# A change to a kernel

A Trainium2 kernel in Tile for eight cores. Each change is traced through the code before it is run; then its result is given, and at the end why.

## The inputs

From the reference program:

~~~python
D_MODEL = 1024
BATCH = 1
SEQ = 1024
DEPTH = 1
CTX_LEN = 256
GRID_W = 64
HEAD_DIM = 64
BRANCH_WIDTH = 512
N_BRANCH = 3
A_HEADS = 8
A_KV_HEADS = 2
WINDOW = 128
B_HEADS = 8
B_KV_HEADS = 2
C_HEADS = 4
C_DK = 128
C_DV = 128
CHUNK = 64
BLOCK = 128
D_FF = 2816
CONV_W = 3
ROPE_THETA = 10000.0
AXIS_ROPE_DIM = HEAD_DIM // 2
N_MOD = 6
EPS = 1e-6
NEG_BIG = -1e30
PROJ_SIZES = (A_HEADS * HEAD_DIM, A_KV_HEADS * HEAD_DIM, A_KV_HEADS * HEAD_DIM,
              B_HEADS * HEAD_DIM, B_KV_HEADS * HEAD_DIM, B_KV_HEADS * HEAD_DIM,
              C_HEADS * C_DK, C_HEADS * C_DK, C_HEADS * C_DK, C_HEADS * C_DV, C_HEADS * C_DV,
              N_BRANCH * D_MODEL)
PROJ_WIDTH = sum(PROJ_SIZES)
kernel_name = 'hybrid_gated_swa_axial_hgrn2_dit'
_drawn_inputs = setup_float32
def setup_float32(seed: int = 0) -> dict:
    key = jax.random.key(0)
    ks = jax.random.split(key, 22)
    nrm = lambda k, shape, s: jax.random.normal(k, shape, jnp.float32) * s
    L = DEPTH
    return {
        'x': nrm(ks[0], (BATCH, SEQ, D_MODEL), 1.0),
        'c': nrm(ks[1], (BATCH, D_MODEL), 1.0),
        'ctx': nrm(ks[2], (BATCH, CTX_LEN, D_MODEL), 1.0),
        'c_ctx': nrm(ks[3], (D_MODEL,), 1.0),
        'w_mod': nrm(ks[4], (L, D_MODEL, N_MOD * D_MODEL), 0.5 * D_MODEL ** -0.5),
        'b_mod': nrm(ks[5], (L, N_MOD * D_MODEL), 0.02),
        'norm_mix': 1.0 + nrm(ks[6], (L, D_MODEL), 0.05),
        'norm_ffn': 1.0 + nrm(ks[7], (L, D_MODEL), 0.05),
        'w_in': nrm(ks[8], (L, D_MODEL, PROJ_WIDTH), D_MODEL ** -0.5),
        'sink_a': nrm(ks[9], (L, A_HEADS), 0.5),
        'qn_b': 1.0 + nrm(ks[10], (L, HEAD_DIM), 0.05),
        'kn_b': 1.0 + nrm(ks[11], (L, HEAD_DIM), 0.05),
        'lb_fwd': nrm(ks[12], (L, C_HEADS * C_DK), 1.0),
        'lb_bwd': nrm(ks[13], (L, C_HEADS * C_DK), 1.0),
        'gn_c': 1.0 + nrm(ks[14], (L, C_DV), 0.05),
        'w_branch': nrm(ks[15], (L, N_BRANCH, BRANCH_WIDTH, D_MODEL), BRANCH_WIDTH ** -0.5),
        'w_out': nrm(ks[16], (L, D_MODEL, D_MODEL), D_MODEL ** -0.5),
        'w_up': nrm(ks[17], (L, D_MODEL, 2 * D_FF), D_MODEL ** -0.5),
        'w_dw': nrm(ks[18], (L, CONV_W, 2 * D_FF), CONV_W ** -0.5),
        'b_dw': nrm(ks[19], (L, 2 * D_FF), 0.02),
        'w_down': nrm(ks[20], (L, D_FF, D_MODEL), D_FF ** -0.5),
        'norm_final': 1.0 + nrm(ks[21], (D_MODEL,), 0.05),
    }
def setup_float32(seed=0):
    import zlib
    import numpy as np
    out = dict(_drawn_inputs(seed))
    spreads = {}
    factors = {'ctx': 4.834,
     'b_mod': 2.888,
     'norm_mix': 6.753,
     'norm_ffn': 3.6,
     'sink_a': 8.0,
     'qn_b': 8.0,
     'kn_b': 8.0,
     'gn_c': 8.0,
     'b_dw': 22.115}
    for name, (base, spread) in spreads.items():
        noise = np.random.default_rng([zlib.crc32(name.encode()), seed]).standard_normal(out[name].shape)
        drawn = base * np.exp(spread * noise) if base else spread * noise
        out[name] = jnp.asarray(drawn.astype(out[name].dtype))
    for name, factor in factors.items():
        out[name] = (out[name] * factor).astype(out[name].dtype)
    return out
def setup_inputs():
    return {k: jnp.asarray(v).astype(jnp.bfloat16) for k, v in setup_float32(0).items()}
~~~

## The kernel

This version passes the check below. Parts that the changes do not touch are left out, as marked.

~~~python
import numpy as np
import ml_dtypes
from contextlib import ExitStack
from concourse import mybir
import concourse.bass as bass
BF = mybir.dt.bfloat16
F32 = mybir.dt.float32
I32 = mybir.dt.int32
U8 = mybir.dt.uint8
AF = mybir.ActivationFunctionType
OP = mybir.AluOpType
AX = mybir.AxisListType
G8 = [list(range(8))]
EPS = 1e-6
def input_shard_spec():
    ax = ("core_a", "core_b", "hbm")
    return {"x": (None, ax, None), "ctx": (None, ax, None)}
def _tables():
    p = np.arange(128)
    ident = (p[:, None] == p[None, :]).astype(np.float32)
    anti = (p[:, None] + p[None, :] == 127).astype(np.float32)
    ones = np.ones((128, 128), np.float32)
    cbf = np.concatenate([ident, anti, ones], 1).astype(ml_dtypes.bfloat16)
    j, t = p[:, None] % 32, np.arange(32)[None, :]
    lv = [(j == t).astype(np.float32)]
    B = 1
    while B < 32:
        m = ((j // (2 * B) == t // (2 * B)) & ((j // B) % 2 == 0)).astype(np.float32)
        lv.append(m[:, [i for i in range(32) if (i // B) % 2 == 1]])
        B *= 2
    masks = np.concatenate(lv, 1).astype(np.uint8)
    pos = np.arange(1024)
    inv = 10000.0 ** (-np.arange(0, 32, 2, dtype=np.float32) / 32)
    ang = np.concatenate([(pos // 64)[:, None] * inv, (pos % 64)[:, None] * inv], 1).astype(np.float32)
    cosd = np.repeat(np.cos(ang), 2, axis=1)
    sind = np.stack([-np.sin(ang), np.sin(ang)], -1).reshape(1024, 64)
    rope = np.concatenate([cosd, sind], 1).reshape(8, 128, 128).astype(np.float32)
    am = np.zeros((8, 128, 384), np.float32)
    q = np.arange(128)
    k = np.arange(384)
    band = np.abs((k[None, :] - 128) - q[:, None]) <= 128
    for s in range(8):
        kp = (s - 1) * 128 + k
        ok = band & (kp >= 0)[None, :] & (kp < 1024)[None, :]
        am[s] = np.where(ok, 0.0, -1e30)
    return cbf, masks, rope, am.astype(ml_dtypes.bfloat16)
def kernel(tc, ins, outs):
    with ExitStack() as es:
        _body(tc, ins, outs, es)
def _body(tc, ins, outs, es):
    nc = tc.nc
    T, SP = nc.tensor, nc.sync
    hold = [False]
    names = {"tensor_tensor", "tensor_scalar", "scalar_tensor_tensor", "tensor_copy", "activation", "reduce_max", "reduce_sum",
             "copy_predicated", "reciprocal", "memset", "tensor_tensor_scan"}
    class InOrder:
        def __init__(self, eng):
            self.eng = eng
        def __getattr__(self, n):
            f = getattr(self.eng, n)
            if n not in names:
                return f
            def g(*a, **k):
                i = f(*a, **k)
                return tc.keep_in_program_order(i) if hold[0] else i
            return g
    V, A, P = InOrder(nc.vector), InOrder(nc.scalar), InOrder(nc.gpsimd)
    act, tt, ts, stt = A.activation, V.tensor_tensor, V.tensor_scalar, V.scalar_tensor_tensor
    strict = [True]
    def pin(i):
        return tc.keep_in_program_order(i) if strict[0] else i
    def ptt(*a):
        return tc.keep_in_program_order(P.tensor_tensor(*a))
    def mm(*a, **k):
        return pin(T.matmul(*a, **k))
    def tr(*a):
        return pin(T.transpose(*a))
    def run(g, n=None):
        while n is None or n > 0:
            if next(g, 0) == 0:
                return
            n = None if n is None else n - 1
    cbf_np, masks_np, rope_np, am_np = _tables()
    d_cbf = nc.inline_tensor(cbf_np, name="d_cbf")
    d_masks = nc.inline_tensor(masks_np, name="d_masks")
    d_rope = nc.inline_tensor(rope_np, name="d_rope")
    d_am = nc.inline_tensor(am_np, name="d_am")
    cp = es.enter_context(tc.sbuf_pool(name="cp", bufs=1))
    wp = es.enter_context(tc.sbuf_pool(name="wp", bufs=8))
    tp = es.enter_context(tc.sbuf_pool(name="tp", bufs=2))
    ps = es.enter_context(tc.psum_pool(name="ps", bufs=4))
    pa = es.enter_context(tc.psum_pool(name="pa", bufs=2))
    def pst(shape, dt=F32):
        return ps.tile(shape, dt, name="mm")
    def psh(shape, dt=F32):
        return pa.tile(shape, dt, name="hg")
    slots = {"KT": "s0", "Sall": "s3", "qhp": "s3", "mg": "s3", "xo": "s3", "fB": "s18", "xm": "s19", "X0": "s18", "X1": "s0", "X3": "s5",
             "E": "s19", "dSl": "s19", "Rm": "s17", "mr": "s17", "pay": "s5", "tg": "s5", "mgb": "s6", "qf": "s6",
             "mT": "s7", "kh2": "s7", "h2": "s8", "kh0": "s8", "h2T": "s9", "sc": "s9", "kls": "s11", "ch": "s11", "ob0": "s11", "ob1": "s15",
             "osend": "s12", "payc": "s12", "xhT": "s13", "vct": "s30", "kcs": "s30", "Kp": "s31", "yc": "s31", "kc": "s32", "VAl": "s32", "kl": "s15", "Sb": "s14", "gc": "s13", "xh": "s18", "cx": "s3", "junk0": "s14", "junk": "s14", "gfin": "s22",
             "qT0": "s20", "qT1": "s21", "kh1": "s22", "kh3": "s23"}
    def sb(shape, dt, name):
        return cp.tile(shape, dt, name=name, tag="t" + slots.get(name, "_" + name))
    KT = sb([128, 10, 4, 192], BF, "KT")
    VV = sb([128, 10, 4, 65], BF, "VV")
    payt = sb([128, 2304], F32, "pay")
    payF = payt[:, 0:1280].rearrange("p (d f) -> p d f", d=8)
    payQV = payt[:, 1280:2304].rearrange("p (d f) -> p d f", d=8)
    pqv = payt[:, 1280:2304].bitcast(BF).rearrange("p (d f) -> p d f", d=8)
    payc = sb([32, 8, 128], BF, "payc")
    Rmt = sb([128, 2304], F32, "Rm")
    Rf = Rmt[:, 0:1280].rearrange("p (d f) -> p d f", d=8)
    Rqv32 = Rmt[:, 1280:2304].rearrange("p (d f) -> p d f", d=8)
    Rqv = Rmt[:, 1280:2304].bitcast(BF).rearrange("p (d f) -> p d f", d=8)
    qv, vv = Rqv[:, :, 0:128], Rqv[:, :, 128:256]
    Fl = Rf[:, :, 0:128]
    Rc = sb([32, 8, 128], BF, "Rc")
    kvdst = [KT[0:64, 1:9].rearrange("p r a b -> p r (a b)"), VV[:, 1:9].rearrange("p r a b -> p r (a b)")]
    mod_g = sb([128, 8, 4], F32, "mod_g")
    mod_g2 = sb([128, 8, 4], F32, "mod_g2")
    orecv = sb([128, 8, 128], BF, "orecv")
    hal = sb([128, 10, 2, 8], BF, "hal")
    hald = hal[:, 1:9].rearrange("p r a b -> p r (a b)")
    ces = ExitStack()
    cc = ces.enter_context(tc.collective(replica_groups=G8, shared_outs=[Rf, Rqv32, Rc[:]] + kvdst + [mod_g[:], mod_g2[:], orecv[:], hald], sems=9))
    def send(i, dst, src, pat):
        kind = "rearrange" if "S f" in pat.split("->")[0] or "S e" in pat.split("->")[0] else "repeat"
        return i, dst, cc.remote_dma_broadcast_einops(dst, src, remote_sem=cc.sems[i], **{kind: pat})
    def wait(t_):
        cc.wait_inc(cc.sems[t_[0]], t_[2], acquire=[t_[1]])
    A2A, AG = "R p S f -> S p R f", "R p f -> S p R f"
    xt = sb([128, 1024], BF, "xt")
    cx = sb([32, 1024], BF, "cx")
    rows = sb([64, 128], BF, "rows")
    cbf = sb([128, 384], BF, "cbf")
    ident, anti, ones = cbf[:, 0:128], cbf[:, 128:256], cbf[:, 256:384]
    def rowload(eng, i, nm, n):
        src = ins[nm][:] if nm == "c_ctx" else ins[nm][0]
        eng.dma_start(out=rows[i:i + n], in_=src.rearrange("(a b) -> a b", b=128))
    crow = sb([16, 128], BF, "crow")
    A.dma_start(out=crow[0:8], in_=ins["c"][0].rearrange("(a b) -> a b", b=128))
    A.dma_start(out=crow[8:16], in_=ins["c_ctx"][:].rearrange("(a b) -> a b", b=128))
    SP.dma_start(out=cbf[:], in_=d_cbf[:, :])
    A.dma_start(out=xt[:], in_=ins["x"][0])
    P.dma_start(out=cx[:], in_=ins["ctx"][0])
    rowload(P, 0, "norm_mix", 8)
    rowload(P, 8, "norm_ffn", 8)
    rowload(P, 16, "b_mod", 48)
    pid_sp = SP.partition_id()
    pid_v = V.partition_id()
    loads = []
    small = []
    def wload(parts, shape=(128, 8, 512), w=None):
        w = wp.tile(list(shape), BF, name="w") if w is None else w
        for o, i in parts:
            dst = o(w)
            h = max(1, dst.shape[1] // 2)
            for lo, hi in ((0, h), (h, dst.shape[1])) if dst.shape[1] > 1 and len(parts) == 1 else ((0, dst.shape[1]),):
                ins_ = SP.dma_start(out=dst[:, lo:hi], in_=i[:, lo:hi])
                loads.append(ins_)
                if len(loads) > 3:
                    tc.add_manual_dep(ins_.ins, loads[-4].ins.name, mybir.DependencyInfo(mybir.DependencyClass.Sync, mybir.DependencyReason.DATA), reason="pace")
                if small and len(loads) > 3:
                    small.pop(0)()
        return w
    rope = sb([128, 128], F32, "rope")
    masks = sb([128, 112], U8, "masks")
    am = sb([128, 384], BF, "am")
    qkn = sb([128, 2, 64], BF, "qkn")
    sink = sb([128, 8], BF, "sink")
    gnr = sb([128, 128], BF, "gnr")
    dwr = [sb([88, 128], BF, "dwr0"), sb([88, 128], BF, "dwr1")]
    kcl = sb([128, 4, 8, 32], BF, "kcl")
    KAl = sb([128, 2, 3, 128], BF, "KAl")
    def later(out, in_):
        small.append(lambda: SP.dma_start(out=out, in_=in_))
    later(rope[:], d_rope[bass.ds(pid_sp, 1)].rearrange("a p f -> (a p) f"))
    later(qkn[:, 0], ins["qn_b"][0:1].broadcast_to([128, 64]))
    later(qkn[:, 1], ins["kn_b"][0:1].broadcast_to([128, 64]))
    later(gnr[:], ins["gn_c"][0:1].broadcast_to([128, 128]))
    later(masks[:], d_masks[:, :])
    later(sink[:], ins["sink_a"][0:1].broadcast_to([128, 8]))
    later(am[:], d_am[bass.ds(pid_sp, 1)].rearrange("a p f -> (a p) f"))
    wmod = ins["w_mod"][0].rearrange("(k p) n -> p k n", p=128)
    w_in = ins["w_in"][0].rearrange("(k p) n -> p k n", p=128)
    def win(c0):
        return wload([(lambda w: w[:], w_in[:, :, c0:c0 + 512])])
    wm01 = wload([(lambda w: w[:, :, 0:256], wmod[:, :, bass.ds(pid_sp * 256, 256)])])
    wkv = wload([(lambda w: w[:, :, 0:256], w_in[:, :, 512:768]), (lambda w: w[:, :, 256:512], w_in[:, :, 1280:1536])])
    wcf, wcb, wbq, wcq, wci = win(2048), win(2560), win(768), win(1536), win(3072)
    waq = win(0)
    for i in range(4):
        src = ins["w_dw"][0, i] if i < 3 else ins["b_dw"][0]
        later(dwr[i // 2][(i % 2) * 44:(i % 2) * 44 + 44], src.rearrange("(a b) -> a b", b=128))
    wcg = win(3584)
    wgt = {i: win(4096 + 512 * i) for i in (4, 5, 2, 3, 0, 1)}
    wm25 = wload([(lambda w: w[:], wmod[:, :, bass.ds(pid_sp * 512 + 2048, 512)])])
    while small:
        small.pop(0)()
    rp = pst([128, 16], BF)
    tr(rp[:], crow[:], ident[0:16, 0:16])
    cT = sb([128, 16], F32, "cT")
    V.tensor_copy(cT[:], rp[:])
    th0 = sb([128, 16], F32, "th0")
    act(th0[:], cT[:], AF.Tanh, scale=0.5)
    scf = sb([128, 16], F32, "scf")
# ... lines 207 to 209 left out
    def rstd_of(*a):
        h, hold[0] = hold[0], False
        r = rstd_(*a)
        hold[0] = h
        return r
    def rstd_(ss, n, name, np_=None, w=None):
        np_, w = np_ or ss.shape[0], w or ss.shape[1]
        def t_(sfx, dt=F32):
            return tp.tile([128, w], dt, name="r%d%s" % (w, sfx))[0:np_]
# ... lines 219 to 240 left out
    V.tensor_copy(mod_s[:], mp[:].rearrange("p a b -> p (a b)"))
    wait(send(5, mod_g[:], mod_s[:], AG))
    def gather(dst, src, pat, **kw):
        pairs = [(dst, src)] if not isinstance(dst, list) else list(zip(dst, src))
        with tc.collective(replica_groups=G8, shared_outs=[d for d, _ in pairs], sems=len(pairs)) as cc:
            ns = [cc.remote_dma_broadcast_einops(d, s, remote_sem=r, **{kw.get("kind", "repeat"): pat}) for (d, s), r in zip(pairs, cc.sems)]
            for (d, s), r, n in zip(pairs, cc.sems, ns):
                cc.wait_inc(r, n, acquire=[d])
    def pms(*a):
        tc.keep_in_program_order(P.memset(*a))
# ... lines 251 to 255 left out
    E = sb([128, 8, 128], F32, "E")
# ... lines 257 to 314 left out
    def qproj(br, w):
        z = pa.tile([128, 512], F32, name="acc")
        for k in range(8):
            mm(z[:], lhsT=hT[:, k, 0:128], rhs=w[:, k, :], start=k == 0, stop=k == 7)
        zqs[br] = z
    def qfin(br):
        rt = P.tensor_tensor if br == 0 else tt
        z = zqs[br]
        qn = tp.tile([128, 512], F32, name="qn", bufs=1)
# ... lines 324 to 330 left out
        qb = tp.tile([128, 8, 64], BF, name="qb", bufs=3)
# ... lines 332 to 334 left out
        a_ = tp.tile([128, 8, 64], F32, name="dg", bufs=1)
        b_ = tp.tile([128, 8, 64], F32, name="rpa", bufs=1)
# ... lines 337 to 343 left out
    def qtrans(br, qb):
        qp = pst([64, 8, 128], BF)
        for h in range(8):
            tr(qp[:, h], qb[:, h], ident)
        act(qTs[br][0:64], qp[:], AF.Copy)
    def ssum64(src, n, np_):
        sq = tp.tile([128, 512], F32, name="sq", bufs=1)
        act(sq[0:np_, 0:n * 64], src, AF.Square)
        ss = tp.tile([128, 8], F32, name="ss8")
        V.reduce_sum(ss[0:np_, 0:n], sq[0:np_, 0:n * 64].rearrange("p (a b) -> p a b", b=64), axis=AX.X)
        return ss
    def fproj(dr, w):
        for h in range(4):
# ... lines 357 to 359 left out
            th = tp.tile([128, 160], F32, name="thf")
# ... lines 361 to 367 left out
    kvp = pa.tile([128, 512], F32, name="acc")
    for k in range(8):
        mm(kvp[:], lhsT=hT[:, k, 0:128], rhs=wkv[:, k, :], start=k == 0, stop=k == 7)
    kvc = pa.tile([128, 512], F32, name="acc")
# ... lines 372 to 393 left out
    ka = tp.tile([128, 256], F32, name="ka", bufs=1)
    act(ka[:, 0:128], kvp[:, 0:128], AF.Copy)
    sq = tp.tile([128, 512], F32, name="sq", bufs=1)
# ... lines 397 to 403 left out
    rpa = tp.tile([128, 512], F32, name="rpa", bufs=1)
    rpb = tp.tile([128, 512], F32, name="rpb", bufs=1)
# ... lines 406 to 415 left out
    kcn = tp.tile([128, 512], F32, name="qn", bufs=1)
# ... lines 417 to 430 left out
    act(Kp[:, :, 160:192], kt[:, 4:8], AF.Copy)
    n3 = send(3, kvdst[0], Kp[:].rearrange("p a b -> p (a b)"), AG)
    n4 = send(4, kvdst[1], Vp[:].rearrange("p a b -> p (a b)"), AG)
    qhp = sb([128, 4, 8, 64], BF, "qhp")
    fB = sb([128, 7, 8, 64], BF, "fB")
# ... lines 436 to 443 left out
    def cqp():
        for h in range(4):
            z = pst([128, 128])
            for k in range(8):
                mm(z[:], lhsT=wcq[:, k, h * 128:(h + 1) * 128], rhs=hT[:, k, 0:128], start=k == 0, stop=k == 7)
            th = tp.tile([128, 160], F32, name="thf")
            act(th[:, 0:128], z[:], AF.Tanh, scale=0.5)
            stt(pqv[:, 2 * h, 0:128], th[:, 0:128], 1.0, z[:], OP.add, OP.mult)
            V.tensor_copy(pqv[:, 2 * h + 1, 0:128], pqv[:, 2 * h, 0:128][:, ::-1])
    def ci1():
        z = pst([128, 512])
        for k in range(8):
            mm(z[:], lhsT=hT[:, k, 0:128], rhs=wci[:, k, :], start=k == 0, stop=k == 7)
        act(pay2[:, :, 0, 128:256], z[:].rearrange("p (h e) -> p h e", h=4), AF.Copy, scale=0.5)
    def ci2():
        z = pst([128, 512])
        mm(z[:], lhsT=anti, rhs=pay2[:, :, 0, 128:256], start=True, stop=True)
        act(pay2[:, :, 1, 128:256], z[:].rearrange("p (h e) -> p h e", h=4), AF.Copy)
        ns[1] = send(1, Rqv32, payQV, A2A)
    def ci3():
        z2 = pst([128, 512])
        for k in range(8):
            mm(z2[0:32], lhsT=hT[:, k, 128:160], rhs=wci[:, k, :], start=k == 0, stop=k == 7)
        act(payc2[:, :, 0], z2[0:32].rearrange("p (h e) -> p h e", h=4), AF.Copy, scale=0.5)
    def ci4():
        z2 = pst([128, 512])
        mm(z2[0:32], lhsT=anti[0:32, 96:128], rhs=payc2[:, :, 0], start=True, stop=True)
        act(payc2[:, :, 1], z2[0:32].rearrange("p (h e) -> p h e", h=4), AF.Copy)
        ns[2] = send(2, Rc[:], payc[:], A2A)
    kx, zl, S0s = {}, {}, []
    def lv(li):
        B = 1 << (li - 1)
        nb = 128 // (2 * B)
        v5 = lambda t_: t_.rearrange("p s (b h t) -> p s b h t", b=nb, h=2)
        return B, nb, v5, v5(Fl), v5(E[:])
    def f_init():
        wait(n0)
        ts(E[:], Fl, -1.0, 1.0, OP.mult, OP.add)
        act(kl[:], Fl, AF.Copy, scale=-1.0, bias=1.0)
# ... lines 483 to 495 left out
    def f_f(li):
        B, nb, v5, f5, k5 = lv(li)
        if nb > 1:
            tt(f5[:, :, :, 1], f5[:, :, :, 1], f5[:, :, :, 0, B - 1:B].broadcast_to([128, 8, nb, B]), OP.mult)
        else:
            tt(f5[:, :, 0, 1], f5[:, :, 0, 1], f5[:, :, 0, 0, B - 1:B].broadcast_to([128, 8, B]), OP.mult)
    def q_lv(li):
        B, nb, v5, f5, k5 = lv(li)
        pk = lambda t_: t_.rearrange("p s (b t) -> p s b t", b=nb)
        tt(pk(qhp[:, li % 4]), v5(qv)[:, :, :, 1], pk(fB[:, li - 1]), OP.mult)
# ... lines 506 to 537 left out
    def sc_diag():
        for b in range(4):
            c = slice(32 * b, 32 * b + 32)
            P.tensor_copy(sc[c, :, c], sct[c])
# ... lines 542 to 544 left out
    def k_last():
        act(kh[0][:], E[:], AF.Copy)
    def q_last():
        P.tensor_tensor(qf[:], qv, Fl, OP.mult)
    def k_tr():
        kp_ = pst([128, 8, 128], BF)
        for s in range(8):
            tr(kp_[:, s], kh[0][:, s], ident)
        act(kls[:], kp_[:], AF.Copy)
    def d_s():
        for hf in range(2):
            z = pst([128, 4, 128])
            for s in range(4):
                mm(z[:, s], lhsT=kls[:, hf * 4 + s], rhs=vv[:, hf * 4 + s], start=True, stop=True)
            V.tensor_copy(dSl[:, hf * 4:hf * 4 + 4], z[:])
# ... lines 560 to 591 left out
    def scan():
        V.tensor_copy(Sall[:, bass.ds(order[0], 1)], S0s[0][:].unsqueeze(1))
        for i in range(7):
            d, d1 = order[i], order[i + 1]
            stt(Sall[:, bass.ds(d1, 1)].rearrange("p a b -> p (a b)"), Sall[:, bass.ds(d, 1)].rearrange("p a b -> p (a b)"),
                Fl[:, bass.ds(d, 1), 127:128].rearrange("p a b -> p (a b)"), dSl[:, bass.ds(d, 1)].rearrange("p a b -> p (a b)"), OP.mult, OP.add)
        act(Sb[:, 0:4], Sall[:, 0:4], AF.Copy)
        V.tensor_copy(Sb[:, 4:8], Sall[:, 4:8])
    def o_out():
        for hf in range(2):
            z = pst([128, 4, 128])
            for s in range(4):
                sl = hf * 4 + s
                mm(z[:, s], lhsT=sc[:, sl], rhs=vv[:, sl], start=True, stop=False)
                mm(z[:, s], lhsT=qf[:, sl], rhs=Sb[:, sl], start=False, stop=True)
            act(osend[:, hf * 4:hf * 4 + 4], z[:], AF.Copy)
# ... lines 608 to 611 left out
    def attn_k():
        P.tensor_copy(kcl[0:64], KT[0:64, 1:9, :, 128:160].rearrange("p r a b -> p a r b"))
        P.tensor_copy(vct[:], KT[0:64, 1:9, :, 160:192].rearrange("p r a b -> p a r b"))
    def attn_v():
        vps = pst([128, 2, 4, 64], BF)
        for j in range(2):
            for i in range(4):
                tr(vps[:, j, i], vct[:, i, 4 * j:4 * j + 4].rearrange("p a b -> p (a b)"), ident[0:64, 0:64])
        act(Vc[:, :, :, 0:64], vps[:], AF.Copy)
    pv = V.snap(pid_v + 0)
    def attn_l():
        for g in range(2):
            V.tensor_copy(KAl[0:64, g], KT[0:64, bass.ds(pv, 3), g, 0:128])
        V.tensor_copy(VAl[:], VV[:, bass.ds(pv, 3), 0:2, :])
# ... lines 626 to 661 left out
    def x_gen(br, g):
# ... lines 663 to 671 left out
        y = pa.tile([128, 4, 65], F32, name="acc")
# ... lines 673 to 680 left out
        def scores(c):
            kx, vx, mk = chunks[c]
            z = pst([128, 4, 128])
            mm(z[:], lhsT=kx, rhs=qT[:, 4 * g:4 * g + 4], start=True, stop=mk is None)
            if mk is not None:
                mm(z[:], lhsT=mk, rhs=ident.unsqueeze(1).broadcast_to([128, 4, 128]), start=False, stop=True)
            pt = tp.tile([128, 4, 128], BF, name="pt", bufs=3)
            act(pt[:], z[:], AF.Exp)
            zs.append(pt)
# ... lines 690 to 697 left out
        den = tp.tile([128, 4], F32, name="den")
# ... lines 699 to 702 left out
        rin = tp.tile([128, 4], F32, name="rin")
# ... lines 704 to 709 left out
    def gates():
        for n_, i in enumerate((-1, 4, 5, 2, 3, 0, 1)):
            w = wcg if i < 0 else wgt[i]
            z = pa.tile([128, 512], F32, name="acc") if n_ < 3 else pst([128, 512])
# ... lines 714 to 719 left out
            else:
                th = tp.tile([128, 512], F32, name="sq", bufs=1)
# ... lines 722 to 730 left out
    def mod_a():
        mp = pst([128, 4])
        for i in range(4):
            for k in range(8):
                mm(mp[:, i:i + 1], lhsT=wm25[:, k, i * 128:(i + 1) * 128], rhs=scT[:, 0, k:k + 1], start=k == 0, stop=k == 7)
        V.tensor_copy(mod_s2[:], mp[:])
        ns[6] = send(6, mod_g2[:], mod_s2[:], AG)
    def mod_b():
        tt(mod2[:], mod_g2[:].rearrange("p a b -> p (a b)"), vecT[:, 32:64], OP.add)
        stt(s4[:], mod2[:, 16:24], 1.0, vecT[:, 8:16], OP.add, OP.mult)
    def ffn_v():
        for i in range(2):
            z = pst([128, 88], BF)
            tr(z[:], dwr[i][:], ident[0:88, 0:88])
            act(dwT[:, 2 * i:2 * i + 2].rearrange("p a b -> p (a b)"), z[:], AF.Copy)
        P.tensor_scalar(dwT[:, :, 0:22], dwT[:, :, 0:22], 0.5, None, OP.mult)
    mrs = []
    def rows_():
        mr = sb([128, 2, 1024], F32, "mr")
        mrs.append(mr)
        for name, col0, scale in ((0, 0, 0.5), (1, 24, 1.0)):
            dg = tp.tile([128, 8, 128], BF, name="dg", bufs=1)
            P.tensor_tensor(dg[:], ident.unsqueeze(1).broadcast_to([128, 8, 128]), mod2[:, col0:col0 + 8].unsqueeze(2).broadcast_to([128, 8, 128]), OP.mult)
            yield 1
            for j in range(2):
                z = pst([128, 512])
                mm(z[:], lhsT=ones, rhs=dg[:, 4 * j:4 * j + 4].rearrange("p a b -> p (a b)"), start=True, stop=True)
                act(mr[:, name, j * 512:(j + 1) * 512], z[:], AF.Copy, scale=scale)
            yield 1
# ... lines 760 to 763 left out
    def ffw(nm, n_, w=None):
        if (nm, n_) not in fw:
            if nm == "U":
                fw[nm, n_] = wload([(lambda w: w[:, :, 0:256], wupv[:, :, n_ * 256:n_ * 256 + 256]),
                                    (lambda w: w[:, :, 256:512], wupv[:, :, 2816 + n_ * 256:2816 + n_ * 256 + 256])], (128, 8, 512), w)
            else:
                m = min(4, 22 - 4 * n_)
                fw[nm, n_] = wload([(lambda w: w[:, 0:m, :], wdv[:, 4 * n_:4 * n_ + m, :])], (128, 4, 1024), w)
        return fw[nm, n_]
# ... lines 773 to 788 left out
    def wl():
        for n in (2, 1, 0):
            wbr.append(wload([(lambda w: w[:], ins["w_branch"][0, n].rearrange("(k p) d -> p k d", p=128))], (128, 4, 1024)))
        wo = ins["w_out"][0].rearrange("(k p) d -> p k d", p=128)
        for j in range(2):
            wout.append(wload([(lambda w: w[:], wo[:, 4 * j:4 * j + 4, :])], (128, 4, 1024)))
    yc = sb([128, 512], BF, "yc")
    def yc_():
        zo = pst([128, 512])
        ov = orecv[:].rearrange("p (h d) e -> p h d e", d=2)
        mm(zo[:].rearrange("p (h e) -> p h e", h=4), lhsT=ident, rhs=ov[:, :, 0], start=True, stop=False)
        mm(zo[:].rearrange("p (h e) -> p h e", h=4), lhsT=anti, rhs=ov[:, :, 1], start=False, stop=True)
        osq = tp.tile([128, 512], F32, name="sq", bufs=1)
        act(osq[:], zo[:], AF.Square)
        sso = sb([128, 4], F32, "sso")
        V.reduce_sum(sso[:], osq[:].rearrange("p (h e) -> p h e", h=4), axis=AX.X)
        yg = tp.tile([128, 512], F32, name="rpa", bufs=1)
        tt(yg[:], zo[:], gc[:], OP.mult)
        ro = rstd_of(sso, 128, "ro")
        yield 1
        tt(yc[:].rearrange("p (h e) -> p h e", h=4), yg[:].rearrange("p (h e) -> p h e", h=4), ro.unsqueeze(2).broadcast_to([128, 4, 128]), OP.mult)
    mg = sb([128, 1024], F32, "mg")
    mgb = sb([128, 1024], BF, "mgb")
    def merge(i, n, y):
        yp = pst([128, 4, 128], BF)
        for k in range(4):
            tr(yp[:, k], y[:, k * 128:(k + 1) * 128], ident)
        yT = tp.tile([128, 4, 128], BF, name="yT")
        act(yT[:], yp[:], AF.Copy)
        yield 1
        for j in range(2):
            z = pst([128, 512])
            for k in range(4):
                mm(z[:], lhsT=yT[:, k], rhs=wbr[i][:, k, j * 512:(j + 1) * 512], start=k == 0, stop=k == 3)
            sl = slice(j * 512, (j + 1) * 512)
            if i == 0:
                stt(mg[:, sl], tg[:, 2 * n + j], 1.0, z[:], OP.add, OP.mult)
            else:
                tmp = tp.tile([128, 512], F32, name="rpb", bufs=1)
                stt(tmp[:], tg[:, 2 * n + j], 1.0, z[:], OP.add, OP.mult)
                if i == 1:
                    P.tensor_tensor(mg[:, sl], mg[:, sl], tmp[:], OP.add)
                else:
                    tt(mgb[:, sl], mg[:, sl], tmp[:], OP.add)
            yield 1
    def merge_a():
        zz = [psh([128, 512]) for _ in range(2)]
        for h in range(2):
            yp = pst([128, 2, 128], BF)
            for k in range(2):
                tr(yp[:, k], yall[0][:, (2 * h + k) * 128:(2 * h + k + 1) * 128], ident)
            yT = tp.tile([128, 2, 128], BF, name="yT")
            act(yT[:], yp[:], AF.Copy)
            if h == 0:
                yield 1
            for j in range(2):
                for k in range(2):
                    mm(zz[j][:], lhsT=yT[:, k], rhs=wbr[2][:, 2 * h + k, j * 512:(j + 1) * 512], start=h + k == 0, stop=h + k == 2)
                if h == 1:
                    sl = slice(j * 512, (j + 1) * 512)
                    tmp = tp.tile([128, 512], F32, name="rpb" if j else "rpa", bufs=1)
                    stt(tmp[:], tg[:, j], 1.0, zz[j][:], OP.add, OP.mult)
                    tt(mgb[:, sl], mg[:, sl], tmp[:], OP.add)
            yield 1
    mk = {}
    def lazy(nm):
        mk_ = {"s0": lambda: s_gen(1, 0), "s1": lambda: s_gen(1, 1), "s2": lambda: s_gen(0, 0), "s3": lambda: s_gen(0, 1),
               "x0": lambda: x_gen(1, 0), "x1": lambda: x_gen(1, 1), "x2": lambda: x_gen(0, 0), "x3": lambda: x_gen(0, 1),
               "cx": ctx_gen, "g": gates, "yc": yc_, "rw": rows_, "m0": lambda: merge(0, 2, yc), "m1": lambda: merge(1, 1, yall[1]), "m2": merge_a}
        if nm in mk_ and nm not in mk:
            mk[nm] = mk_[nm]()
        return mk.get(nm)
    def osnd():
        wait(send(7, orecv[:], osend[:], "R p S f -> S p R f"))
    def step(t_):
        nm = t_.split(":")[0]
        ar = int(t_.split(":")[1]) if ":" in t_ else None
        if lazy(nm) is not None:
            run(mk[nm], ar or 1)
        elif nm in ("K", "Kp"):
            f_k(ar, nm == "Kp")
        elif nm == "QP":
            qproj(ar, (waq, wbq)[ar])
            mk["q%d" % ar] = qfin(ar)
        elif nm == "QT":
            qtrans(ar, qbs[ar])
        elif nm == "W":
            wait({0: n0, 3: n3, 4: n4}.get(ar) or ns[ar])
        else:
            f_ = {"cq": cqp, "c1": ci1, "c2": ci2, "c3": ci3, "c4": ci4, "F0": f_init, "F": f_f, "Q": q_lv, "L": s_lv, "E": e_lv, "dg": sc_diag, "kl": k_last,
                  "ql": q_last, "kt": k_tr, "dS": d_s, "scan": scan, "o": o_out, "osnd": osnd, "ak": attn_k, "av": attn_v, "al": attn_l,
                  "ma": mod_a, "mb": mod_b, "fv": ffn_v, "wl": wl, "wx": wx}[nm]
            f_() if ar is None else f_(ar)
    seq = """QP:1 cq q1 F0 K:1 c1 F:1 q1 c2 q1:3 W:3 W:4 ak c3 K:2 F:2 QT:1 c4 QP:0 K:3 q0 F:3 W:1 W:2
    s0 Kp:4 Q:1 L:0 Q:2 L:1 E:0 F:4 s0 g Kp:5 L:2 E:1 Q:3 g s0 L:3 E:2 F:5 Kp:6 Q:4 g s0 L:4 E:3 F:6 K:7 Q:5 g s0 L:5 E:4 F:7 kl cx ql q0:3
    Q:6 g s0 L:6 E:5 Q:7 wx:0 g s0 L:7 s0 av E:6 E:7 s0:9 kt g s1 x0 s1 x0 g dg s1 x0 dS s1 x0 g cx s1 x0 QT:0 s1 x0 cx s1 x0 s1:9 scan x0 g x0 ma al x0 g s2 x0 s2 o osnd x0 g x0:9
    x1 s2 x1 s2 x1 g s2 x1 s2:9 x1 s3 g:2 wl wx:1 x1 s3 x1 W:6 mb s3 x1 s3 rw x1 yc s3:9 x1 rw x1 rw yc x1 fv rw x1 x2 x1:9 wx:2 m0 x2 m0 x2 m0 wx:3 x2 m1 x2 m1 x2:9 x3 m1 wx:4 x3 m2 x3 x3:9 m2:9 wx:5"""
    for t_ in seq.split():
        step(t_)
    m2r, m5r = mrs[0][:, 0], mrs[0][:, 1]
    gfin = sb([128, 1024], BF, "gfin")
    A.dma_start(out=gfin[:], in_=ins["norm_final"][:].unsqueeze(0).broadcast_to([128, 1024]))
    junk = sb([128, 1024], BF, "junk")
    mT = sb([128, 8, 128], BF, "mT")
    xm = sb([128, 1024], F32, "xm")
    ssm = sb([128, 4], F32, "ssm")
    zs_ = [pst([128, 512]) for _ in range(2)]
    for h in range(2):
        mt = psh([128, 4, 128], BF)
        for k in range(4):
            tr(mt[:, k], mgb[:, (4 * h + k) * 128:(4 * h + k + 1) * 128], ident)
        act(mT[:, 4 * h:4 * h + 4], mt[:], AF.Copy)
        for j in range(2):
            for k in range(4):
                mm(zs_[j][:], lhsT=mT[:, 4 * h + k], rhs=wout[h][:, k, j * 512:(j + 1) * 512], start=h + k == 0, stop=h + k == 4)
            if h == 1:
                for q in range(2):
                    sl = slice(j * 512 + q * 256, j * 512 + q * 256 + 256)
                    tt(xm[:, sl], zs_[j][:, q * 256:q * 256 + 256], m2r[:, sl], OP.mult)
                    tt(xm[:, sl], xm[:, sl], xt[:, sl], OP.add)
                    act(junk[:, sl], xm[:, sl], AF.Square, accum_out=ssm[:, 2 * j + q:2 * j + q + 1])
    def warm(n):
        z = pst([128, 512])
        for _ in range(n):
            mm(z[:], lhsT=ident, rhs=gfin[:, 0:512], start=True, stop=True)
    warm(12)
    ssm1 = sb([128, 1], F32, "ssm1")
    V.reduce_sum(ssm1[:], ssm[:], axis=AX.X)
    rm = rstd_of(ssm1, 1024, "rm")
    h2 = sb([128, 1024], BF, "h2")
    h2T = sb([128, 8, 130], BF, "h2T")
    hps = [pst([128, 4, 128], BF) for _ in range(2)]
    for h in range(2):
        ts(h2[:, h * 512:h * 512 + 512], xm[:, h * 512:h * 512 + 512], rm, None, OP.mult)
        for k in range(4):
            tr(hps[h][:, k], h2[:, (4 * h + k) * 128:(4 * h + k + 1) * 128], ident)
    for k in range(4):
        ts(h2T[:, k + 4, 1:129], hps[1][:, k], s4[:, k + 4:k + 5], mod2[:, 12 + k:13 + k], OP.mult, OP.add)
        act(h2T[:, k, 1:129], hps[0][:, k], AF.Identity, bias=mod2[:, 8 + k:9 + k], scale=s4[:, k:k + 1])
    warm(7)
    hal_s = sb([128, 2, 8], BF, "hal_s")
    V.tensor_copy(hal_s[:, 0], h2T[:, :, 1])
    V.tensor_copy(hal_s[:, 1], h2T[:, :, 128])
    wait(send(8, hald, hal_s[:].rearrange("p a b -> p (a b)"), AG))
    ces.close()
    pv2 = V.snap(pid_v + 2)
    V.tensor_copy(h2T[:, :, 0], hal[:, bass.ds(pv, 1), 1].rearrange("p a b -> p (a b)"))
    V.tensor_copy(h2T[:, :, 129], hal[:, bass.ds(pv2, 1), 0].rearrange("p a b -> p (a b)"))
    dn = [pa.tile([128, 512], F32, name="acc") for _ in range(2)]
    st = {}
    def up(i):
        wu = ffw("U", i // 2)
        if i % 4 == 0:
            ffw("D", i // 4)
        us = [psh([128, 130]), pst([128, 130])]
        if i:
            mid(i - 1)
        cv = tp.tile([128, 2, 128], F32, name="pt", bufs=3)
        cv2 = tp.tile([128, 2, 128], F32, name="qb", bufs=3)
        for a in (1, 0):
            for k in range(8):
                mm(us[a][:], lhsT=wu[:, k, a * 256 + (i % 2) * 128:a * 256 + (i % 2) * 128 + 128], rhs=h2T[:, k, :], start=k == 0, stop=k == 7)
        for a in (1, 0):
            c = a * 22 + i
            act(cv[:, a], us[a][:, 1:129], AF.Identity, bias=dwT[:, 3, c:c + 1], scale=dwT[:, 1, c:c + 1])
            stt(cv2[:, a], us[a][:, 0:128], dwT[:, 0, c:c + 1], cv[:, a], OP.mult, OP.add)
            stt(cv[:, a], us[a][:, 2:130], dwT[:, 2, c:c + 1], cv2[:, a], OP.mult, OP.add)
        st[i] = cv
        tg_ = tp.tile([128, 128], F32, name="tgf", bufs=3)
        act(tg_[:], cv[:, 1], AF.Tanh, scale=0.5)
        st[i] = (cv, tg_)
    def mid(i):
        cv, tg_ = st[i]
        sg = tp.tile([128, 128], F32, name="sgf", bufs=3)
        stt(sg[:], tg_[:], 1.0, cv[:, 1], OP.add, OP.mult)
        ab = tp.tile([128, 128], BF, name="ab", bufs=3)
        (P.tensor_tensor if i < 21 else tt)(ab[:], sg[:], cv[:, 0], OP.mult)
        st[i] = ab
    def down(i):
        for j in range(2):
            mm(dn[j][:], lhsT=st[i][:], rhs=fw["D", i // 4][:, i % 4, j * 512:(j + 1) * 512], start=i == 0, stop=i == 21)
    for i in range(22):
        up(i)
        if i >= 2:
            down(i - 2)
    mid(21)
    ev = [wp.tile([128, 8, 512], BF, name="w") for _ in range(2)]
    fcc = es.enter_context(tc.collective(replica_groups=G8, shared_outs=[e[:] for e in ev], sems=2))
    down(20)
    down(21)
    hold[0] = strict[0] = False
    xo = sb([128, 1024], F32, "xo")
    sso2 = sb([128, 2], F32, "sso2")
    for j in range(2):
        sl = slice(j * 512, (j + 1) * 512)
        tt(xo[:, sl], dn[j][:], m5r[:, sl], OP.mult)
        tt(xo[:, sl], xo[:, sl], xm[:, sl], OP.add)
        act(junk[:, sl], xo[:, sl], AF.Square, accum_out=sso2[:, j:j + 1])
    ssf = sb([128, 1], F32, "ssf")
    tt(ssf[:], sso2[:, 0:1], sso2[:, 1:2], OP.add)
    rf = rstd_of(ssf, 1024, "rf")
    ob = [sb([128, 512], BF, "ob%d" % j) for j in range(2)]
    for j in range(2):
        stt(ob[j][:], xo[:, j * 512:j * 512 + 512], rf, gfin[:, j * 512:j * 512 + 512], OP.mult, OP.mult)
    nn = [fcc.remote_dma_broadcast_einops(ev[j][:], ob[j][:], remote_sem=fcc.sems[j], repeat=AG) for j in range(2)]
    for j in range(2):
        fcc.wait_inc(fcc.sems[j], nn[j], acquire=[ev[j][:]])
        SP.dma_start(out=outs[0][0].rearrange("(r p) d -> p r d", p=128)[:, :, j * 512:j * 512 + 512], in_=ev[j][:])
~~~

## The check

Each version is built for the chip and then run in the instruction-level simulator with its race detector on. The run must end, and the outputs must be finite and agree with the reference within bounds. A version can fail by a data race, a semaphore race, a deadlock, NaN or inf, wrong values, a read of memory that it has not written, or a refusal by the build. The simulator fills memory that was never written with NaN and refuses most reads of bytes that still belong to an earlier tile. Tile gives a tile its slot at its first write; tiles of one tag take their slots in the order in which the code first writes them, while other ready work may be reordered; a deadlock over slots is found when the kernel is built.

## Change 1, to the kernel above

~~~diff
--- before.py
+++ after.py
@@ -3,6 +3,7 @@
 from contextlib import ExitStack
 from concourse import mybir
 import concourse.bass as bass
+from concourse.libnrt import PhysicalAddress, logical_to_physical_core_id, get_dma_mask_from_physical
 BF = mybir.dt.bfloat16
 F32 = mybir.dt.float32
 I32 = mybir.dt.int32
@@ -990,7 +991,20 @@
     ob = [sb([128, 512], BF, "ob%d" % j) for j in range(2)]
     for j in range(2):
         stt(ob[j][:], xo[:, j * 512:j * 512 + 512], rf, gfin[:, j * 512:j * 512 + 512], OP.mult, OP.mult)
-    nn = [fcc.remote_dma_broadcast_einops(ev[j][:], ob[j][:], remote_sem=fcc.sems[j], repeat=AG) for j in range(2)]
     for j in range(2):
-        fcc.wait_inc(fcc.sems[j], nn[j], acquire=[ev[j][:]])
-        SP.dma_start(out=outs[0][0].rearrange("(r p) d -> p r d", p=128)[:, :, j * 512:j * 512 + 512], in_=ev[j][:])
+        SP.dma_start(out=outs[0][0][0:128, j * 512:j * 512 + 512], in_=ob[j][:])
+    for arm in tc.SwitchCoreId([mybir.EngineType.Pool], n=512):
+        rank = arm.logical % 8
+        root = PhysicalAddress.from_phys(logical_to_physical_core_id(arm.logical - rank, arm.node_id_4), node_id=arm.node_id_4)
+        for j in range(2):
+            if rank:
+                fcc.remote_dma(ev[j][:, rank], ob[j][:], remote_sem=fcc.sems[j], pid=root.pnc, routing_id=root.rid,
+                               dma_engine_mask=get_dma_mask_from_physical(arm.pa.phys, root.phys))
+            else:
+                if j == 0:
+                    fcc.wait_entry_barrier(synchronizes=[])
+                core = [logical_to_physical_core_id(arm.logical + r_, arm.node_id_4) for r_ in range(8)]
+                fcc.wait_inc(fcc.sems[j], sum(get_dma_mask_from_physical(c, core[0]).bit_count() for c in core[1:]), acquire=[ev[j][:]])
+    ov = outs[0][0].rearrange("(r p) d -> p r d", p=128)
+    for j in range(2):
+        SP.dma_start(out=ov[:, 1:8, j * 512:j * 512 + 512], in_=ev[j][:, 1:8])
~~~

### Trace

1. Hunks in order.
 - The import adds `PhysicalAddress`, `logical_to_physical_core_id` and `get_dma_mask_from_physical`.
 - The eight-way broadcast `nn = [...]` with its two `wait_inc` calls and two full stores is removed.
 - Two stores of `ob[j]` to rows 0 to 127 of `outs[0][0]` are added.
 - A per-core switch on Pool is added. Ranks 1 to 7 issue `fcc.remote_dma` into `ev[j][:, rank]` of a root core. Rank 0 calls `wait_entry_barrier` and `wait_inc` on `fcc.sems[j]`.
 - Two stores of `ev[j][:, 1:8]` to `ov[:, 1:8]` are added, outside the switch.
 - Touched: `ob0` (tag s11), `ob1` (tag s15), the two `ev` tiles of tag `w`, `fcc.sems[0..1]` and the output. No PSUM and no new tile.

2. Shapes. `ev[j]` is [128, 8, 512] bf16, so `ev[j][:, rank]` is [128, 512], the shape of `ob[j]`. `ov[:, 1:8, 0:512]` is [128, 7, 512], as is `ev[0][:, 1:8]`. `outs[0][0][0:128, 0:512]` is [128, 512], and with j=1 the columns are 512 to 1023. All are bf16, so no DMA casts. Rows 0 to 127 and rows 128 to 1023 are disjoint, so the two kinds of store do not overlap in DRAM. Bounds hold.

3. Source of the sends: is `ob[j]` complete before it leaves? `stt(ob[j][:], xo[...], rf, gfin[...])` writes it. The SP store and the remote DMA both name `ob[j]` as input, so Tile has a read-after-write edge for each. Two readers of one tile do not conflict. DMA touches SBUF here, never PSUM.

4. Addressing. With logical cores 0 to 7, logical 0 gives rank 0, logical 3 gives rank 3 and root `3 - 3 = 0`, logical 7 gives rank 7 and root 0. For logical 11, rank is 3 and root is 8. Each sender writes its own slot: rank 1 writes slot 1, rank 3 slot 3, rank 7 slot 7. No two senders overlap, and slot 0 is left alone.

5. Semaphore count at the root. Sender r passes `get_dma_mask_from_physical(arm.pa.phys, root.phys)`. The root sums `bit_count()` over `core[1:]` with arguments `(c, core[0])`, the same source and destination. If each engine of a mask posts one increment, the total equals the awaited sum: with 16 bits each it would be 112, with 2 bits each 14. The Trainium skill's page on DMA says that each participating engine's last descriptor is a strongly ordered +1, and that only the full count means all data landed. Seven sends share one semaphore, and that page warns about sharing. The hazard there is a partial threshold filled by a later DMA. Here the threshold is the sum of all seven and there is no eighth sender, so no subset can meet it. `sems[0]` and `sems[1]` are separate for the two halves. How the simulator's increment relates to a mask is not on the page, so this rests on the matching expressions.

6. Can a sender write the root's `ev` while the root still reads old weights from that slot? `ev` is named in `shared_outs` of `fcc`, opened after `mid(21)`, and the root, which sends nothing, calls `fcc.wait_entry_barrier(synchronizes=[])` once at j=0. The root therefore takes part in the entry handshake before its wait. What `remote_dma` does with the barrier on the sender is builder behaviour that the printed lines do not show.

7. Waiting cycle? Ranks 1 to 7 send without waiting for root data, and the root waits only for them. The SP stores from `ob` precede the switch and wait only on VectorE. The final stores wait on Pool's switch. No edge runs back from the last stores to a send, so the printed lines hold no cycle.

8. Final reads at rank 0: who writes `ev[j][:, 1:8]` before `in_=ev[j][:, 1:8]`? Ranks 1 to 7 write exactly those seven slots, and `wait_inc(..., acquire=[ev[j][:]])` covers both halves. Slot 0 is never read from `ev`, since `ob` supplies rows 0 to 127. The root's output is complete: rows 0 to 127 from rank 0, rows 128 to 255 from rank 1, up to rows 896 to 1023 from rank 7.

9. The same reads at rank 3. The last loop stands after the switch, so every core runs it. At rank 3 the arm executes only two `remote_dma` calls, whose destination lies on the root core. Who writes rank 3's local `ev[0][:, 1:8]`? Rank 1 sends to the root, rank 7 sends to the root, the root sends nothing, and no local instruction writes `ev`. The removed broadcast with `repeat=AG` was the writer on every core, and the removed wait was its acquire. On seven of eight cores both are gone while the read remains.

10. What lies in those bytes at rank 3? `ev` comes from `wp.tile([128, 8, 512], BF, name="w")`, one of eight rotating slots that earlier held weights loaded by `wload`. The slot belongs to the new `ev` tile, and its contents are an earlier tile's weights. The check states that most such reads are refused. Could the `shared_outs` entry count as a write of the bytes? It may give Tile an owner and an ordering, but it moves no data. Whether the simulator then treats them as valid is not shown.

11. Output on ranks 1 to 7. Step 8 covers the root only. At rank 3, `outs[0][0][0:128]` receives rank 3's rows (384 to 511 of the true result), and rows 128 to 1023 receive stale bytes. If those cores' outputs are compared, values are wrong as well. The printed lines do not say which cores are compared.

12. Weighing. Root traffic, shapes and counts close. The open fault is the unconditional read of `ev[j][:, 1:8]` on ranks 1 to 7, which no write on those cores precedes on any schedule. It is met at the final stores, before any comparison of values, so it ranks above the wrong rows of step 11. The doubt is whether the collective's ownership of `ev` satisfies the simulator and whether only the root's output counts, in which case the version would pass. The forecast is a refused read of another tile's data.

Verdict before the run: it reads memory that it has not written, or goes out of bounds (chance of passing: 36 in 100).

### Result

The version read memory that it had not written, or went out of bounds.

~~~text
concourse.bass_interp.WorkerFailure: Worker process crashed during simulation: 2 (exit code 1), 4 (exit code 1), 5 (exit code 1), 6 (exit code 1), 7 (exit code 1), 8 (exit code 1)
Worker 2 raised RuntimeError: Attempt to read data for sbuf tensor w_2723 (id: 395) accessed memory that's potentially conflicting with
- w_1758 (line 155, id: 247)
(The other workers' errors are in this exception's `raised`, and on stderr.)
~~~

## Trying a fix

Steps 9 and 10 found it: worker 2's w_2723 (id 395) is a final store's `ev` tile, and w_1758 (id 247, line 155) a weight tile previously on its bytes. The final stores belong in the root's arm, on Pool, the switch's only engine.

~~~diff
--- before.py
+++ after.py
@@ -994,4 +994,5 @@
     for j in range(2):
         SP.dma_start(out=outs[0][0][0:128, j * 512:j * 512 + 512], in_=ob[j][:])
+    ov = outs[0][0].rearrange("(r p) d -> p r d", p=128)
     for arm in tc.SwitchCoreId([mybir.EngineType.Pool], n=512):
         rank = arm.logical % 8
@@ -1006,5 +1007,3 @@
                 core = [logical_to_physical_core_id(arm.logical + r_, arm.node_id_4) for r_ in range(8)]
                 fcc.wait_inc(fcc.sems[j], sum(get_dma_mask_from_physical(c, core[0]).bit_count() for c in core[1:]), acquire=[ev[j][:]])
-    ov = outs[0][0].rearrange("(r p) d -> p r d", p=128)
-    for j in range(2):
-        SP.dma_start(out=ov[:, 1:8, j * 512:j * 512 + 512], in_=ev[j][:, 1:8])
+                P.dma_start(out=ov[:, 1:8, j * 512:j * 512 + 512], in_=ev[j][:, 1:8])
~~~

Only rank 0 now reads `ev[j][:, 1:8]`, inside the arm whose `wait_inc` names the seven senders' count, so no other core touches unwritten slots. The hidden risks are that the awaited count does not match the increments, that a Pool store in an arm is refused, and that outputs of ranks 1 to 7 are compared, which would fail any version that gathers at the root only. The last weighs most. Chance of passing: 70 in 100.

The patched version passed the check.

The two runs together bear out that the read of `ev[j][:, 1:8]` on cores that receive nothing was the fault, and the last shows that the counts and a Pool store in the arm hold in the simulator; the patched version was not run on a chip. The patch cures the fault. It gives up only the issue of these stores from SP. A separate branch for rank 0 after the join would be another place for them.

## Why change 1 failed

The rule comes from the check and the message: most reads of bytes that still belong to an earlier tile are refused, this store's among them, and naming `ev` in `shared_outs` does not write them. Before the change the `repeat=AG` broadcast filled both tiles on every core, and the two `wait_inc` calls ordered the full stores after it.

On a chip, by the code, the seven cores would store stale bytes into rows 128 to 1023 of their own outputs. The patched version leaves those rows unwritten there.

The trace in hindsight. Steps 9 and 10 decided it. The result settles step 10's doubt, since `shared_outs` did not make the bytes valid.

Step 6 is false in "before its wait" as an order of execution: `wait_inc` by default executes nothing and holds no engine; later accesses of `acquire=[ev[j][:]]` wait. Step 7 is false likewise where "The final stores wait on Pool's switch" leaves the wait for the data to Pool: the final stores themselves carry the wait for the count. They stand after the join, so on every core they wait for the largest count of the arms, to which the join pads the others. So step 9 is false in "both are gone": on ranks 1 to 7 the later read still has a wait, and only the write is missing.

Step 6's sender-side barrier and step 5's increments per mask rested on unseen behaviour; the patched version keeps both and passed. Of step 11, rows 0 to 127 on ranks 1 to 7 still receive the core's own rows in the patched version, and rows 128 to 1023 are left unwritten there, so incomplete outputs on those cores are not a fault under this check.

To carry over. When an all-core broadcast is replaced by sends to one root, check that every read of the receive buffer, including reads after the per-core switch, reads only bytes that something has written into that buffer's own tile on the core that runs it, not bytes that still belong to an earlier tile.
